# Pipelining the always-run overflow block of the layer-0 MoE through the expert loop, with stacked halves, two gather buffers, a smaller DMA scratch and one more weight slot per layer

A Trainium2 kernel in Tile, reviewed for correctness before it was run.

## The reference

~~~python
import jax, jax.numpy as jnp
from jax import lax
import numpy as np
D_MODEL = 1024
BATCH = 1
SEQ = 256
DEPTH = 2
GRID_W = 64
CTX_LEN = 256
MLA_HEADS = 8
QK_NOPE = 64
QK_ROPE = 32
V_HEAD = 64
Q_LORA = 384
KV_LORA = 256
ROPE_BASE = 10000.0
Q_BLOCK = 128
MLA_SCALE = (QK_NOPE + QK_ROPE) ** -0.5
MLSTM_HEADS = 4
MQK = 64
MV = 128
CHUNK = 64
FGATE_BIAS_LO = 3.0
FGATE_BIAS_HI = 6.0
N_GROUPS = 4
EXPERTS_PER_GROUP = 8
N_EXPERTS = N_GROUPS * EXPERTS_PER_GROUP
TOP_K_IN_GROUP = 2
D_EXPERT = 256
DEEPNORM_ALPHA = (2 * DEPTH) ** 0.25
DEEPNORM_BETA = (8 * DEPTH) ** -0.25
LN_EPS = 1e-6
IN_SIZES = (Q_LORA, KV_LORA + QK_ROPE, MLSTM_HEADS * MQK, MLSTM_HEADS * MQK,
            MLSTM_HEADS * MV, MLSTM_HEADS * MV, 4 * MLSTM_HEADS, 2 * D_MODEL)
D_IN = sum(IN_SIZES)
F32 = jnp.float32
kernel_name = 'hybrid_mla_mlstm_hmoe_dit'
def layer_norm(x, g=None, b=None):
    xf = x.astype(F32)
    mu = xf.mean(-1, keepdims=True)
    var = jnp.square(xf - mu).mean(-1, keepdims=True)
    y = (xf - mu) * lax.rsqrt(var + LN_EPS)
    if g is not None:
        y = y * g + b
    return y.astype(x.dtype)
def rms_norm(x, g):
    xf = x.astype(F32)
    y = xf * lax.rsqrt(jnp.mean(xf * xf, -1, keepdims=True) + LN_EPS) * g
    return y.astype(x.dtype)
def modulate(x, shift, scale):
    return layer_norm(x) * (1 + scale) + shift
def rope_tables(rows):
    row, col = jnp.meshgrid(jnp.arange(rows, dtype=F32), jnp.arange(GRID_W, dtype=F32), indexing='ij')
    row, col = row.reshape(-1), col.reshape(-1)
    half = QK_ROPE // 2
    inv = ROPE_BASE ** (-jnp.arange(0, half, 2, dtype=F32) / half)
    ar, ac = row[:, None] * inv, col[:, None] * inv
    ang = jnp.concatenate([ar, ar, ac, ac], axis=-1)
    ang = jnp.concatenate([jnp.zeros((CTX_LEN, QK_ROPE), F32), ang], axis=0)
    return jnp.cos(ang), jnp.sin(ang)
def apply_rope(x, cos, sin):
    a1, a2, b1, b2 = jnp.split(x, 4, axis=-1)
    rot = jnp.concatenate([-a2, a1, -b2, b1], axis=-1)
    return (x * cos + rot * sin).astype(x.dtype)
def attend(qn, qr, kn, kr, v):
    s = jnp.einsum('bqhd,bkhd->bhqk', qn, kn) + jnp.einsum('bqhr,bkr->bhqk', qr, kr)
    p = jax.nn.softmax(s.astype(F32) * MLA_SCALE, axis=-1)
    return jnp.einsum('bhqk,bkhd->bqhd', p.astype(v.dtype), v)
def mla_branch(pqd, pkv, cos, sin, w_uq, w_uk, w_uv, g_qn, g_kvn):
    B, T, _ = pqd.shape
    S = T - CTX_LEN
    q = (rms_norm(pqd, g_qn) @ w_uq).reshape(B, T, MLA_HEADS, QK_NOPE + QK_ROPE)
    qn = q[..., :QK_NOPE]
    qr = apply_rope(q[..., QK_NOPE:], cos[:, None], sin[:, None])
    ckv = rms_norm(pkv[..., :KV_LORA], g_kvn)
    kr = apply_rope(pkv[..., KV_LORA:], cos, sin)
    kn = (ckv @ w_uk).reshape(B, T, MLA_HEADS, QK_NOPE)
    v = (ckv @ w_uv).reshape(B, T, MLA_HEADS, V_HEAD)
    oc = attend(qn[:, :CTX_LEN], qr[:, :CTX_LEN], kn[:, :CTX_LEN], kr[:, :CTX_LEN], v[:, :CTX_LEN])
    nb = S // Q_BLOCK
    def blocks(a):
        return jnp.moveaxis(a[:, CTX_LEN:].reshape(B, nb, Q_BLOCK, *a.shape[2:]), 1, 0)
    ol = lax.map(lambda qs: attend(qs[0], qs[1], kn, kr, v), (blocks(qn), blocks(qr)))
    ol = jnp.moveaxis(ol, 0, 1).reshape(B, S, MLA_HEADS * V_HEAD)
    return jnp.concatenate([oc.reshape(B, CTX_LEN, MLA_HEADS * V_HEAD), ol], axis=1)
def mlstm_chunked(q, k, v, ig, lf, state):
    B, H, T, _ = q.shape
    nc = T // CHUNK
    def chunks(a):
        return jnp.moveaxis(a.reshape(B, H, nc, CHUNK, *a.shape[3:]), 2, 0)
    tril = jnp.tril(jnp.ones((CHUNK, CHUNK), bool))
    def step(carry, xs):
        C, n, m = carry
        qc, kc, vc, ic, fc = xs
        b = jnp.cumsum(fc, axis=-1)
        dlog = jnp.where(tril, b[..., :, None] - b[..., None, :] + ic[..., None, :], -jnp.inf)
        inter = b + m[..., None]
        mj = jnp.maximum(inter, dlog.max(-1))
        w = jnp.exp(dlog - mj[..., None])
        sc = jnp.exp(inter - mj)
        qk = jnp.einsum('bhjd,bhsd->bhjs', qc, kc) * w
        num = jnp.einsum('bhjs,bhsv->bhjv', qk, vc) + sc[..., None] * jnp.einsum('bhjd,bhdv->bhjv', qc, C)
        nq = qk.sum(-1) + sc * jnp.einsum('bhjd,bhd->bhj', qc, n)
        h = num / jnp.maximum(jnp.abs(nq), jnp.exp(-mj))[..., None]
        bl = b[..., -1]
        wlog = bl[..., None] - b + ic
        m_new = jnp.maximum(bl + m, wlog.max(-1))
        ws = jnp.exp(wlog - m_new[..., None])
        sd = jnp.exp(bl + m - m_new)
        C_new = sd[..., None, None] * C + jnp.einsum('bhs,bhsd,bhsv->bhdv', ws, kc, vc)
        n_new = sd[..., None] * n + jnp.einsum('bhs,bhsd->bhd', ws, kc)
        return (C_new, n_new, m_new), h
    state, h = lax.scan(step, state, tuple(chunks(a) for a in (q, k, v, ig, lf)))
    return jnp.moveaxis(h, 0, 2).reshape(B, H, T, MV), state
def mlstm_branch(pq, pk, pv, po, pg, b_gates, g_mh):
    B, T, _ = pq.shape
    def heads(a):
        return jnp.moveaxis(a.reshape(B, T, MLSTM_HEADS, -1), 1, 2).astype(F32)
    q = heads(pq) * MQK ** -0.5
    k = heads(pk)
    v = heads(pv)
    gates = jnp.moveaxis((pg.astype(F32) + b_gates.astype(F32)).reshape(B, T, 4, MLSTM_HEADS), 1, 3)
    zero = (jnp.zeros((B, MLSTM_HEADS, MQK, MV), F32),
            jnp.zeros((B, MLSTM_HEADS, MQK), F32),
            jnp.zeros((B, MLSTM_HEADS), F32))
    def direction(ig, f_pre, reverse):
        lf = jax.nn.log_sigmoid(f_pre)
        def seg(a, lo, hi):
            a = a[:, :, lo:hi]
            return jnp.flip(a, axis=2) if reverse else a
        args = (q, k, v, ig, lf)
        hc, st = mlstm_chunked(*(seg(a, 0, CTX_LEN) for a in args), zero)
        hl, _ = mlstm_chunked(*(seg(a, CTX_LEN, T) for a in args), st)
        if reverse:
            hc, hl = jnp.flip(hc, axis=2), jnp.flip(hl, axis=2)
        return jnp.concatenate([hc, hl], axis=2)
    h = direction(gates[:, 0], gates[:, 1], False) + direction(gates[:, 2], gates[:, 3], True)
    h = layer_norm(h) * g_mh.reshape(MLSTM_HEADS, 1, MV)
    h = jnp.moveaxis(h, 1, 2).reshape(B, T, MLSTM_HEADS * MV)
    return (h * jax.nn.sigmoid(po.astype(F32))).astype(pq.dtype)
def token_mixer(hc, hl, cos, sin, w_in, b_gates, w_uq, w_uk, w_uv, g_qn, g_kvn, g_mh,
                w_bo_mla, w_bo_mlstm, w_out):
    h = jnp.concatenate([hc, hl], axis=1)
    p = h @ w_in
    pqd, pkv, pq, pk, pv, po, pg, pm = jnp.split(p, np.cumsum(IN_SIZES)[:-1].tolist(), axis=-1)
    y_mla = mla_branch(pqd, pkv, cos, sin, w_uq, w_uk, w_uv, g_qn, g_kvn) @ w_bo_mla
    y_mlstm = mlstm_branch(pq, pk, pv, po, pg, b_gates, g_mh) @ w_bo_mlstm
    g_a, g_b = jnp.split(jax.nn.sigmoid(pm), 2, axis=-1)
    y = (g_a * y_mla + g_b * y_mlstm) @ w_out
    return y[:, :CTX_LEN], y[:, CTX_LEN:]
def hier_moe(h, w_rg, b_rg, w_re, b_re, w_e_gate, w_e_up, w_e_down):
    B, N, _ = h.shape
    lg = (h @ w_rg + b_rg).astype(F32)
    grp = jnp.argmax(lg, axis=-1)
    p_grp = jnp.take_along_axis(jax.nn.softmax(lg, axis=-1), grp[..., None], axis=-1)
    le = (h @ w_re + b_re).astype(F32).reshape(B, N, N_GROUPS, EXPERTS_PER_GROUP)
    le = jnp.take_along_axis(le, grp[..., None, None], axis=2)[..., 0, :]
    w_top, i_top = lax.top_k(jax.nn.softmax(le, axis=-1), TOP_K_IN_GROUP)
    w_top = w_top / w_top.sum(-1, keepdims=True) * p_grp
    eid = grp[..., None] * EXPERTS_PER_GROUP + i_top
    comb = jnp.einsum('bnk,bnke->bne', w_top, jax.nn.one_hot(eid, N_EXPERTS, dtype=F32))
    y = jnp.zeros_like(h)
    for g in range(N_GROUPS):
        sl = slice(g * EXPERTS_PER_GROUP, (g + 1) * EXPERTS_PER_GROUP)
        a = jnp.einsum('bnd,edf->bnef', h, w_e_gate[sl])
        u = jnp.einsum('bnd,edf->bnef', h, w_e_up[sl])
        hid = jax.nn.silu(a) * u * comb[..., sl, None].astype(h.dtype)
        y = y + jnp.einsum('bnef,efd->bnd', hid, w_e_down[sl])
    return y
def setup_inputs(seed: int = 0) -> dict:
    key = jax.random.key(seed)
    ks = iter(jax.random.split(key, 40))
    L, D = DEPTH, D_MODEL
    def nrm(shape, scale):
        return jax.random.normal(next(ks), shape, F32) * scale
    def gain(shape):
        return 1.0 + nrm(shape, 0.05)
    fg = jnp.linspace(FGATE_BIAS_LO, FGATE_BIAS_HI, MLSTM_HEADS, dtype=F32)
    b_gates = jnp.concatenate([nrm((L, MLSTM_HEADS), 0.1), fg + nrm((L, MLSTM_HEADS), 0.1),
                               nrm((L, MLSTM_HEADS), 0.1), fg + nrm((L, MLSTM_HEADS), 0.1)], axis=-1)
    return {
        'x': nrm((BATCH, SEQ, D), 1.0),
        'c': nrm((BATCH, D), 1.0),
        'ctx': nrm((BATCH, CTX_LEN, D), 1.0),
        'c_ctx': nrm((D,), 1.0),
        'w_ada': nrm((L, D, 6 * D), D ** -0.5),
        'b_ada': nrm((L, 6 * D), 0.1),
        'w_in': nrm((L, D, D_IN), D ** -0.5),
        'b_gates': b_gates,
        'w_uq': nrm((L, Q_LORA, MLA_HEADS * (QK_NOPE + QK_ROPE)), Q_LORA ** -0.5),
        'w_uk': nrm((L, KV_LORA, MLA_HEADS * QK_NOPE), KV_LORA ** -0.5),
        'w_uv': nrm((L, KV_LORA, MLA_HEADS * V_HEAD), KV_LORA ** -0.5),
        'g_qn': gain((L, Q_LORA)),
        'g_kvn': gain((L, KV_LORA)),
        'g_mh': gain((L, MLSTM_HEADS * MV)),
        'w_bo_mla': nrm((L, MLA_HEADS * V_HEAD, D), (MLA_HEADS * V_HEAD) ** -0.5 * DEEPNORM_BETA),
        'w_bo_mlstm': nrm((L, MLSTM_HEADS * MV, D), (MLSTM_HEADS * MV) ** -0.5 * DEEPNORM_BETA),
        'w_out': nrm((L, D, D), D ** -0.5 * DEEPNORM_BETA),
        'ln1_g': gain((L, D)),
        'ln1_b': nrm((L, D), 0.02),
        'w_rg': nrm((L, D, N_GROUPS), D ** -0.5),
        'b_rg': nrm((L, N_GROUPS), 0.01),
        'w_re': nrm((L, D, N_EXPERTS), D ** -0.5),
        'b_re': nrm((L, N_EXPERTS), 0.01),
        'w_e_gate': nrm((L, N_EXPERTS, D, D_EXPERT), D ** -0.5),
        'w_e_up': nrm((L, N_EXPERTS, D, D_EXPERT), D ** -0.5),
        'w_e_down': nrm((L, N_EXPERTS, D_EXPERT, D), D_EXPERT ** -0.5 * DEEPNORM_BETA),
        'ln2_g': gain((L, D)),
        'ln2_b': nrm((L, D), 0.02),
    }
def reference(x, c, ctx, c_ctx, w_ada, b_ada, w_in, b_gates, w_uq, w_uk, w_uv, g_qn, g_kvn, g_mh,
              w_bo_mla, w_bo_mlstm, w_out, ln1_g, ln1_b, w_rg, b_rg, w_re, b_re,
              w_e_gate, w_e_up, w_e_down, ln2_g, ln2_b):
    ROWS = x.shape[1] // GRID_W
    cos, sin = rope_tables(ROWS)
    xl, xc = x, ctx
    s_lat, s_ctx = jax.nn.silu(c), jax.nn.silu(c_ctx)
    for l in range(DEPTH):
        last = l == DEPTH - 1
        sh1l, sc1l, g1l, sh2l, sc2l, g2l = [m[:, None, :] for m in jnp.split(s_lat @ w_ada[l] + b_ada[l], 6, axis=-1)]
        sh1c, sc1c, g1c, sh2c, sc2c, g2c = jnp.split(s_ctx @ w_ada[l] + b_ada[l], 6, axis=-1)
        yc, yl = token_mixer(modulate(xc, sh1c, sc1c), modulate(xl, sh1l, sc1l), cos, sin,
                             w_in[l], b_gates[l], w_uq[l], w_uk[l], w_uv[l], g_qn[l], g_kvn[l], g_mh[l],
                             w_bo_mla[l], w_bo_mlstm[l], w_out[l])
        xl = layer_norm(DEEPNORM_ALPHA * xl + g1l * yl, ln1_g[l], ln1_b[l])
        moe_args = (w_rg[l], b_rg[l], w_re[l], b_re[l], w_e_gate[l], w_e_up[l], w_e_down[l])
        if not last:
            xc = layer_norm(DEEPNORM_ALPHA * xc + g1c * yc, ln1_g[l], ln1_b[l])
            xc = layer_norm(DEEPNORM_ALPHA * xc + g2c * hier_moe(modulate(xc, sh2c, sc2c), *moe_args),
                            ln2_g[l], ln2_b[l])
        xl = layer_norm(DEEPNORM_ALPHA * xl + g2l * hier_moe(modulate(xl, sh2l, sc2l), *moe_args),
                        ln2_g[l], ln2_b[l])
    return xl
_drawn_inputs = setup_inputs
def setup_inputs(seed=0):
    import zlib
    import numpy as np
    out = dict(_drawn_inputs(seed))
    spreads = {}
    factors = {'w_uq': 2.898,
     'w_uk': 3.654,
     'g_qn': 8.0,
     'g_kvn': 8.0,
     'g_mh': 7.329,
     'b_rg': 4.593,
     'b_re': 3.996}
    for name, (base, spread) in spreads.items():
        noise = np.random.default_rng([zlib.crc32(name.encode()), seed]).standard_normal(out[name].shape)
        drawn = base * np.exp(spread * noise) if base else spread * noise
        out[name] = __import__('jax').numpy.asarray(drawn.astype(out[name].dtype))
    for name, factor in factors.items():
        out[name] = (out[name] * factor).astype(out[name].dtype)
    return out
~~~

## The kernel before

This version passed the check below.

Parts that the change does not touch are left out, as marked.

~~~python
import math
from contextlib import ExitStack
import numpy as np
import concourse.bass as bass
import concourse.tile as tile
from concourse import mybir
F32 = mybir.dt.float32
F32R = mybir.dt.float32r
BF16 = mybir.dt.bfloat16
I32 = mybir.dt.int32
AF = mybir.ActivationFunctionType
OP = mybir.AluOpType
AX = mybir.AxisListType
D = 1024
NCTX = 256
T = 512
NT = 4
L = 2
DIN = 4272
E = 32
EPS = 1e-6
ALPHA = (2 * L) ** 0.25
SCALE = 96 ** -0.5
GUESS = float(0x5F3759DF - 2 ** 22 - 2 ** 31)
BIG = 1e30
NSTAT = 2048
C_ID, C_CAPF, C_CAPB, C_TRI, C_IOTA, C_QTAB, C_CK, C_SK, C_MISC = (
    0, 128, 256, 384, 512, 768, 1280, 1408, 1536)
M_SID, M_SGN, M_I4, M_I32, M_E64, M_T64, M_OB = 0, 1, 33, 37, 69, 101, 108
N_MISC = 128
N_CST = C_MISC + N_MISC
# ... lines 32 to 62 left out
INS = ["x", "c", "ctx", "c_ctx", "w_ada", "b_ada", "w_in", "b_gates", "w_uq", "w_uk", "w_uv", "g_qn", "g_kvn",
       "g_mh", "w_bo_mla", "w_bo_mlstm", "w_out", "ln1_g", "ln1_b", "w_rg", "b_rg", "w_re", "b_re",
       "w_e_gate", "w_e_up", "w_e_down", "ln2_g", "ln2_b"]
NA = 0
# ... lines 67 to 69 left out
IA = 0
GP = 5
class Kern:
    NW = 4
    NU = 40
    NST = 12
    NPM = 4
    UW = 516
# ... lines 78 to 86 left out
    def u(self, dt=F32, name="u"):
        return self.mp.tile([128, self.UW], dt, tag="u", name=name, bufs=self.NU)[:, 0:512]
    def st(self, dt=F32, name="st"):
        return self.cp.tile([128, 512], dt, tag="st", name=name, bufs=self.NST)
    def pm(self, dt=F32, name="pm"):
        return self.cp.tile([128, 512], dt, tag="pm", name=name, bufs=self.NPM)
    def sm(self, shape, name, dt=F32, bufs=3):
        return self.cur.tile(shape, dt, tag="sm_" + name, name=name, bufs=bufs)
    def ps(self, kind="g", dt=F32):
        return self.pp.tile([128, 512], dt, tag="ps_" + kind, name="ps_" + kind, bufs=self.PSB[kind])
    def w(self, name="w"):
        if self.half is None:
            t = self.wp.tile([128, 2048], F32, tag="W", name=name, bufs=self.NW)
# ... lines 100 to 103 left out
    def wm(self, name="w"):
# ... lines 105 to 110 left out
        return self.wp.tile([128, 2048], F32, tag="W", name=name, bufs=self.NW)
    def w2(self, name="w2"):
        return self.ep.tile([128, 2048], F32, tag="W2", name=name, bufs=self.NW2)
# ... lines 114 to 125 left out
    def sub(self, out, a, b):
        self.rr += 1
        eng = self.nc.gpsimd if self.rr % 3 == 0 else self.nc.vector
        eng.tensor_tensor(out=out, in0=a, in1=b, op=OP.subtract)
    def split_sb(self, src, name="s", weights=False):
        n = 1
        for s in src.shape[1:]:
# ... lines 133 to 135 left out
        def view(t):
            v = t[0:pn]
            if len(src.shape) == 3:
                v = v.rearrange("p (a b) -> p a b", a=src.shape[1])
            return v
        self.nc.scalar.activation(view(hi), src, AF.Copy)
        self.sub(view(lo), src, view(hi).bitcast(F32))
        return view(hi), view(lo)
    def pair(self, n, name, weights=False):
        new = self.st if weights else self.u
        if n <= 256:
            a = new(F32R, name)
            return a[:, 0:n], a[:, 256:256 + n]
        return [new(F32R, name + c)[:, 0:n] for c in "hl"]
    def split_ps(self, src, hi, lo):
        self.nc.scalar.activation(hi, src, AF.Copy)
        self.nc.vector.tensor_tensor(out=lo, in0=src, in1=hi.bitcast(F32), op=OP.subtract)
    def mm3(self, out, terms):
        n = len(terms)
        for i, (ah, al, bh, bl) in enumerate(terms):
            self.nc.tensor.matmul(out, lhsT=ah, rhs=bh, start=(i == 0), stop=False)
            self.nc.tensor.matmul(out, lhsT=ah, rhs=bl, start=False, stop=False)
            self.nc.tensor.matmul(out, lhsT=al, rhs=bh, start=False, stop=(i == n - 1))
    def ln_stats(self, xs, eps=EPS):
        nc = self.nc
        n = len(xs)
        mv, r, v, a = (self.ss_tile([128, 4 if nm == "mv" else 2], nm) for nm in ("mv", "r", "v", "a"))
        mv = mv.rearrange("p (t c) -> p t c", c=2)
        for i, x in enumerate(xs):
            st = self.ss_tile([128, 2, 6], "st")
            for h in range(2):
                nc.vector.bn_stats(st[:, h], x[:, h * 512:(h + 1) * 512])
            nc.vector.bn_aggr(mv[:, i], st)
        for i in range(n):
            c = slice(i, i + 1)
# ... lines 171 to 178 left out
    def ss_tile(self, shape, name):
        return self.cp.tile(shape, F32, tag="ln_" + name, name="ln_" + name, bufs=5)
    def affine(self, dst, src, mean, r, g, b, fast):
        nc = self.nc
        if not fast:
            nb = self.ss_tile([128, 1], "nb")
            nc.vector.scalar_tensor_tensor(nb, mean, -1.0, r, op0=OP.mult, op1=OP.mult)
        for h in range(2):
            d, x = dst[h], src[h]
            if fast:
                nc.vector.scalar_tensor_tensor(d, x, mean, g[h], op0=OP.subtract, op1=OP.mult)
                nc.vector.scalar_tensor_tensor(d, d, r, b[h], op0=OP.mult, op1=OP.add)
            else:
                nc.scalar.activation(d, x, AF.Identity, scale=r, bias=nb)
                nc.gpsimd.tensor_tensor(out=d, in0=d, in1=g[h], op=OP.mult)
                nc.vector.tensor_tensor(out=d, in0=d, in1=b[h], op=OP.add)
    def router_weights(self, l):
        nc, I = self.nc, self.I
        self.wr = wr = self.cp.tile([128, 8, 36], F32, tag="wr", name="wr", bufs=1)
        self.br = self.cp.tile([128, 36], F32, tag="br", name="br", bufs=1)
        for o, w, nm in ((0, 4, "rg"), (4, 32, "re")):
            for t, src in ((wr[:, :, o:o + w], I["w_" + nm][l].rearrange("(k p) n -> p k n", p=128)),
                           (self.br[:, o:o + w], I["b_" + nm][l].partition_broadcast(128))):
                self.tc.keep_in_program_order(nc.sync.dma_start(out=t, in_=src))
        self.lgt = self.cp.tile([128, NT, 36], F32, tag="lgt", name="lgt", bufs=1)
    def logits(self, ts, out):
        nc = self.nc
        for t in ts:
            hT = []
            for g in range(2):
                p = self.ps("ta"[t % 2])
                for k in range(4):
                    nc.tensor.transpose(p[:, k * 128:(k + 1) * 128], self.h2[t][g][:, k * 128:(k + 1) * 128], self.ident)
                hT.append(self.pm(name="h2T"))
                nc.scalar.activation(hT[g], p, AF.Copy)
            for k in range(8):
                nc.tensor.matmul(out[:, t * 36:t * 36 + 36], lhsT=hT[k // 4][:, (k % 4) * 128:(k % 4) * 128 + 128],
                                 rhs=self.wr[:, k], start=(k == 0), stop=(k == 7))
    def rows_of(self, src, name, new):
        res = []
        for h in range(2):
            t = new(name=name)
            self.nc.sync.dma_start(out=t, in_=src[h * 512:(h + 1) * 512].partition_broadcast(128))
            res.append(t)
        return res
    def halves2(self, x):
        return [x[:, 0:1024], x[:, 1024:2048]]
    def halves(self, x):
        return [x[:, 0:512], x[:, 512:1024]]
    def run(self):
        tc, nc, I = self.tc, self.nc, self.I
        with ExitStack() as ctx:
            self.cp = ctx.enter_context(tc.tile_pool(name="const", bufs=1))
            self.wp = ctx.enter_context(tc.tile_pool(name="wslots", bufs=self.NW))
            self.dp = ctx.enter_context(tc.tile_pool(name="dram", bufs=1, space=bass.MemoryType.DRAM))
            self.cur = self.cp
            self.setup()
            for l in range(L):
                self.l = l
                self.PSB = {"g": 2, "a": 3, "t": 2, "d": 1}
                self.half, self.wi = None, -1
                self.NU = 34 if l == L - 1 else 40
                with tc.tile_pool(name=f"mix{l}", bufs=1, reuse_waits="tile") as self.mp, \
                        tc.tile_pool(name=f"psx{l}", bufs=1, space=bass.MemoryType.PSUM, reuse_waits="tile") as self.pp:
                    self.cur = self.mp
                    self.mixer(l)
                if self.stop == f"mix{l}":
                    return
                self.PSB = {"g": 1, "a": 2, "t": 2, "d": 3}
                self.NW2 = 9 if l == L - 1 else 7
                self.spare = [self.X01] if l == L - 1 else []
                with tc.tile_pool(name=f"moe{l}", bufs=1, reuse_waits="tile") as self.ep, \
                        tc.tile_pool(name=f"psm{l}", bufs=1, space=bass.MemoryType.PSUM, reuse_waits="tile") as self.pp:
                    self.cur = self.ep
                    self.moe(l)
                if self.stop == f"moe{l}":
                    return
    def setup(self):
        nc, I = self.nc, self.I
        cst = self.cst = self.cp.tile([128, N_CST - C_CAPF], F32, name="cst")
        self.X01 = self.cp.tile([128, 2 * D], F32, name="X01")
        self.X = [self.X01[:, t * D:(t + 1) * D] if t < 2 else self.cp.tile([128, D], F32, name=f"X{t}") for t in range(NT)]
        self.cr = self.cp.tile([128, 2, 8], F32, name="cr")
        nc.sync.dma_start(out=self.cr[:, 0], in_=I["c_ctx"].rearrange("(p k) -> p k", k=8))
        nc.sync.dma_start(out=self.cr[:, 1], in_=I["c"].rearrange("o (p k) -> p (o k)", k=8))
        for t in range(NT):
            src = I["ctx"] if t < 2 else I["x"]
            nc.scalar.dma_start(out=self.X[t], in_=src[0, (t % 2) * 128:(t % 2) * 128 + 128, :])
            if t == 0:
                self.ident = self.cp.tile([128, 128], F32, name="ident")
                nc.scalar.dma_start(out=self.ident, in_=I["cst"][:, C_ID:C_ID + 128])
        self.capf = cst[:, C_CAPF - C_CAPF:C_CAPF - C_CAPF + 128]
        self.capb = cst[:, C_CAPB - C_CAPF:C_CAPB - C_CAPF + 128]
        self.misc = cst[:, C_MISC - C_CAPF:C_MISC - C_CAPF + N_MISC]
        self.identr = self.cp.tile([64, 64], F32R, name="identr")
        nc.scalar.activation(self.identr, self.ident[0:64, 0:64], AF.Copy)
        self.sT = self.cp.tile([128, 8, 32], F32, name="sT")
        nc.gpsimd.memset(self.sT, 0.0)
        th = self.sm([128, 2, 8], "th")
        nc.scalar.activation(th, self.cr, AF.Tanh, scale=0.5)
        nc.vector.scalar_tensor_tensor(th, th, 1.0, self.cr, op0=OP.add, op1=OP.mult)
        nc.vector.tensor_scalar(self.sT[:, :, 0:2].rearrange("p k r -> p r k"), th, 0.5, None, op0=OP.mult)
        self.h2_d = [self.dp.tile([(NT - 2 * l) * 128, D], F32, name=f"h2d{l}") for l in range(L)]
        self.ada_d = [self.dp.tile([2, 6 * D], F32, name=f"ada{l}") for l in range(L)]
        self.zeros = self.cp.tile([128, 1], F32, name="zeros")
        nc.gpsimd.memset(self.zeros, 0.0)
        self.trib = self.cp.tile([128, 128], BF16, name="trib")
        self.onesb = self.cp.tile([128, 128], BF16, name="onesb")
# ... lines 287 to 289 left out
        for l in range(L):
            bg, gq, gk = (self.cp.tile([128, w], F32, name=f"{nm}{l}") for nm, w in (("bg", 16), ("gq", 3), ("gk", 2)))
            self.bcast(bg, I["b_gates"][l])
            nc.gpsimd.dma_start(out=gq, in_=I["g_qn"][l].rearrange("(k p) -> p k", p=128))
            nc.gpsimd.dma_start(out=gk, in_=I["g_kvn"][l].rearrange("(k p) -> p k", p=128))
            self.small.append((bg, gq, gk))
        self.ss = [self.cp.tile([128, 2, 2, 8], F32, name=f"ss{l}") for l in range(L)]
    def ada(self, l, g, late=False):
        nc, I = self.nc, self.I
        wv = I["w_ada"][l].rearrange("(p k) n -> k p n", k=8)
        ps = self.ps("d")
        def bias():
            bt = self.pm(name="bada") if late else (self.u(name="bada") if first else self.w("bada")[:, 0:512])
            for c in range(4):
                a = g * 2048 + c * 512
                (nc.gpsimd if first else nc.sync).dma_start(out=bt[32 * c:32 * c + 32],
                                                            in_=I["b_ada"][l, a:a + 512].partition_broadcast(32))
            return bt
        first = l == 0 and g == 0
        bt = bias() if first else None
        for kb in range(8):
            if late:
                t = self.wm("wada")
                wt = self.halves2(t)
            else:
# ... lines 315 to 323 left out
            if kb < 7:
                yield
        bt = bias() if bt is None else bt
        nc.vector.tensor_tensor(out=bt, in0=ps, in1=bt, op=OP.add)
        if g == 0:
            self.ada_cols(l, bt)
        for r in range(2):
            dst = self.ada_d[l][r:r + 1, g * 2048:g * 2048 + 2048].rearrange("o (c n) -> (o c) n", c=4)
            (nc.gpsimd if l else nc.sync).dma_start(out=dst, in_=bt[r:128:32])
        yield
    def ada_cols(self, l, o):
        nc = self.nc
        p = self.ps("t")
        for j in range(4):
            nc.tensor.transpose(p[:, j * 128:(j + 1) * 128], o[:, j * 128:(j + 1) * 128], self.ident)
        pv = p.rearrange("p (j w c r) -> p j w c r", j=4, w=2, c=2)
        for r in range(2):
            for w in range(2):
                nc.vector.tensor_scalar(self.ss[l][:, r, w].rearrange("p (c j) -> p j c", c=2), pv[:, :, w, :, r],
                                        float(w), None, op0=OP.add)
    def ada_row(self, l, r, w):
        return self.ada_d[l][r, w * D:(w + 1) * D]
    def bcast(self, dst, row):
        self.nc.gpsimd.dma_start(out=dst, in_=row.partition_broadcast(128))
    @staticmethod
    def drain(g):
        for _ in g:
            pass
# ... lines 352 to 356 left out
    def weave(main, steps, fills):
        done = [0.0] * len(fills)
        for i in range(steps):
            next(main, None)
            for j, (g, n) in enumerate(fills):
                want = n * (i + 1) / steps
                while done[j] < want:
                    done[j] += 1
                    next(g, None)
    def load_cols(self, src, c0, n, extra=None):
        nk = src.shape[0] // 128
        tot = n + (extra[1] if extra else 0)
        kt = 1024 // tot
        kt = 4 if kt >= 4 else kt
        sv = src.rearrange("(k p) n -> p k n", p=128)
        res = []
        for k in range(0, nk, kt):
            v = self.w("wc")[:, 0:kt * tot].rearrange("p (k n) -> p k n", k=kt)
            for o, c, m in [(0, c0, n)] + ([(n, *extra)] if extra else []):
                self.nc.sync.dma_start(out=v[:, :, o:o + m], in_=sv[:, k:k + kt, c:c + m])
            res.append(v)
        return res
    def wsplit(self, vs, cols=None):
# ... lines 380 to 390 left out
    def mixer(self, l):
        tc, nc, I = self.tc, self.nc, self.I
        last = l == L - 1
        QT = [2, 3] if last else [0, 1, 2, 3]
# ... lines 395 to 399 left out
        hh = mp.tile([128, 8, 512], F32R, tag="hT", name="hTh", bufs=2)
        hl = mp.tile([128, 8, 512], F32R, tag="hT", name="hTl", bufs=2)
# ... lines 402 to 443 left out
        if l == 0:
# ... lines 445 to 449 left out
            for k in range(8):
# ... lines 451 to 463 left out
                for t in range(NT):
# ... lines 465 to 467 left out
                    nc.tensor.matmul(o, lhsT=hl[:, k, ts], rhs=wkr[k][0], start=False, stop=(k == 7))
        def tm(v, toks, ws=None):
            ws = ws or self.wsplit(v)
            n = v[0].shape[2]
# ... lines 472 to 491 left out
        GN = 2 * l
# ... lines 493 to 501 left out
        V1 = [mp.tile([128, self.UW], F32, tag="u", name="v1", bufs=self.NU).rearrange("p (a b) -> p a b", a=NT)
# ... lines 503 to 576 left out
        A = self.mla_setup(l, QT, qd, kd, krg[:, :, 0:32])
# ... lines 578 to 604 left out
        LR = 16 - 16 * l
# ... lines 606 to 623 left out
        wh = mp.tile([128, 8, 512], F32R, tag="hT", name="woh", bufs=2)
        wl = mp.tile([128, 8, 512], F32R, tag="hT", name="wol", bufs=2)
# ... lines 626 to 633 left out
        def project(t, h):
            hs = slice(h * 512, h * 512 + 512)
            s = slice((t - QT[0]) * 128, (t - QT[0]) * 128 + 128)
            X = self.X[t][:, hs]
# ... lines 638 to 742 left out
    def mlstm(self, l, QT, gates, mq, mk, V1, tpo, out):
# ... lines 744 to 751 left out
        P = {}
# ... lines 753 to 852 left out
    def mla_setup(self, l, QT, qd, kd, kr):
# ... lines 854 to 859 left out
        S = {}
# ... lines 861 to 953 left out
        PT = {}
        def soft(h):
            for grp in ([0, 1], [2], [3]):
# ... lines 957 to 969 left out
                P = self.u(name="P")
# ... lines 971 to 975 left out
                for i in range(ng):
                    nc.vector.tensor_scalar(P[:, i * nk:i * nk + nk], P[:, i * nk:i * nk + nk], su[:, i:i + 1], None,
                                            op0=OP.mult)
                    for kt in range(nk // 128):
                        pt[h, kt, grp[i]] = P[:, i * nk + kt * 128:i * nk + kt * 128 + 128]
        def turn(h):
            for kts in ([0], [1], [2, 3]) if nqt == 4 else ([0, 1], [2, 3]):
                tp = self.ps("t")
# ... lines 984 to 1026 left out
    def route(self, l, QT):
# ... lines 1028 to 1030 left out
        V = nc.vector
# ... lines 1032 to 1087 left out
        V.tensor_copy(rk, p[:, 0:c0 + 32].rearrange("p (t c) -> p t c", c=32))
        ov = self.pm(name="ov")[:, 0:224].rearrange("p (a b) -> p a b", a=32)
        V.tensor_tensor(out=ov, in0=rk[:, n, :, None].to_broadcast([128, 32, 7]),
                        in1=misc[:, M_T64:M_T64 + 7][:, None, :].to_broadcast([128, 32, 7]), op=OP.is_gt)
        nov = red("rnov", ov, OP.add)
        cum = sm([128, 32], "rcum", bufs=1)
        V.tensor_tensor_scan(cum, nov, self.zeros.to_broadcast([128, 32]), 0.0, op0=OP.add, op1=OP.add)
        base = tt("rbase", cum, nov, OP.subtract)
        V.tensor_scalar(base, base, 64.0, float(NSTAT - 64), op0=OP.mult, op1=OP.add)
        V.tensor_tensor(out=base, in0=base, in1=misc[:, M_E64:M_E64 + 32], op=OP.subtract)
        rt = self.pm(name="rt")[:, 0:64 * n].rearrange("p (c t e) -> p c t e", c=2, t=n)
        r, bb = sm([128, 2, n], "rr", bufs=1), sm([128, 2, n], "rb", bufs=1)
        V.tensor_tensor(out=rt, in0=oh, in1=rk[:, None, 0:n].to_broadcast([128, 2, n, 32]), op=OP.mult)
        V.tensor_reduce(out=r, in_=rt, axis=AX.X, op=OP.add)
        rt = self.pm(name="rt")[:, 0:64 * n].rearrange("p (c t e) -> p c t e", c=2, t=n)
        V.tensor_tensor(out=rt.rearrange("p c t e -> p (c t) e"), in0=oh.rearrange("p c t e -> p (c t) e"),
                        in1=base[:, None, :].to_broadcast([128, 2 * n, 32]), op=OP.mult)
# ... lines 1105 to 1110 left out
    def route_rows(self, l, q, cum, n):
        nc, sm, misc, V = self.nc, self.sm, self.misc, self.nc.vector
        rows = self.ep.tile([128, 4, n * 128], F32, tag="rows", name="rows", bufs=1)
        for c in range(4):
            p = self.ps("t")
            for i in range(n):
                nc.tensor.transpose(p[:, i * 128:(i + 1) * 128], q[:, c, i:i + 1].to_broadcast([128, 128]), self.ident)
            if c < 2:
                V.tensor_scalar(rows[:, c, 0:n * 128], p[:, 0:n * 128], misc[:, M_SID:M_SID + 1], None, op0=OP.subtract)
            else:
                nc.scalar.activation(rows[:, c, 0:n * 128], p[:, 0:n * 128], AF.Copy)
        eo = self.pm(name="eo").rearrange("p (a b) -> p a b", a=16)
        V.tensor_tensor(out=eo, in0=cum[:, None, :].to_broadcast([128, 16, 32]),
                        in1=misc[:, M_OB:M_OB + 16][:, :, None].to_broadcast([128, 16, 32]), op=OP.is_le)
# ... lines 1125 to 1127 left out
        idx = sm([128, 16], "ridx", I32, bufs=1)
        V.tensor_scalar(idx, eb, misc[:, M_SID:M_SID + 1], float(l * E * 128), op0=OP.add, op1=OP.add)
        cnt = sm([1, 1], "rcnt", I32, bufs=1)
        V.tensor_copy(cnt, cum[0:1, 31:32])
        return rows, idx, cnt
    def moe(self, l):
        tc, nc, I, sm, ep = self.tc, self.nc, self.I, self.sm, self.ep
        last = l == L - 1
        QT = [2, 3] if last else [0, 1, 2, 3]
        n = len(QT)
        N = n * 128
        kinds = sorted(set(t // 2 for t in QT))
        q, cum = self.route(l, QT)
        g2 = {}
        for r in kinds:
            g2[r] = self.rows_of(self.ada_row(l, r, 5), "g2",
                                 lambda name: ep.tile([128, 512], F32, tag="g2", name=name, bufs=n))
            for x in g2[r]:
                nc.vector.tensor_scalar(x, x, 1.0 / ALPHA, None, op0=OP.mult)
        we = [I[nm].rearrange("l e (p k) n -> (l e p) (k n)", p=128) for nm in ("w_e_gate", "w_e_up", "w_e_down")]
        def load(es):
            res = {}
            for c in range(2):
                for e in es:
                    wt = self.wm("we")
                    r0 = (l * E + e) * 128
                    for i in range(2):
# ... lines 1155 to 1159 left out
        def load_down(es, by_cols):
            res = {}
            wt = {e: self.wm("we") for e in es}
            for c in range(2):
                for e in es:
# ... lines 1165 to 1174 left out
            return res
        def load_indexed(ob, new=None):
            def part(dst, i, o):
                nc.gpsimd.indirect_dma_start(out=dst, out_offset=None, in_=we[i],
                                             in_offset=bass.IndirectOffsetOnAxis(ap=idx[:, ob:ob + 1], axis=0),
                                             element_offset=o)
            W, Wd = {}, {}
            if new is None:
                for k in range(8):
                    wt = self.st(name="wx")
                    for i in range(2):
                        part(wt[:, i * 256:i * 256 + 256], i, k * 256)
                    W[0, k] = wt.rearrange("p (g n) -> p g n", g=2)
                for c in range(2):
                    for h in range(2):
                        Wd[0, c, h] = self.st(name="wx")
                        part(Wd[0, c, h], 2, c * 1024 + h * 512)
                return W, Wd
            for c in range(2):
                wt = new("wx")
                for i in range(2):
                    part(wt[:, i * 1024:i * 1024 + 1024], i, c * 1024)
                wv = wt.rearrange("p (g k n) -> p g k n", g=2, k=4)
                for k in range(4):
                    W[0, 4 * c + k] = wv[:, :, k]
            wt = new("wx")
            for c in range(2):
                part(wt[:, c * 1024:c * 1024 + 1024], 2, c * 1024)
                for h in range(2):
                    Wd[0, c, h] = wt[:, c * 1024 + h * 512:c * 1024 + h * 512 + 512]
            return W, Wd
        iot = ep.tile([128, N], F32, name="iot")
        for i in range(n // 2):
            nc.gpsimd.tensor_scalar(iot[:, i * 256:i * 256 + 256], self.cst[:, C_IOTA - C_CAPF:C_IOTA - C_CAPF + 256],
                                    256.0 * (i - 2), None, op0=OP.add)
        xrs = [ep.tile([128, D], F32, tag=f"xr{i}", name="xr", bufs=1) for i in range(3)]
        for x in xrs:
            nc.gpsimd.memset(x, 0.0)
        xi = [0]
        def gather(tok, m, x=None):
            ti = sm([128, 1], "ti", I32)
            if x is None:
                x = xrs[xi[0] % 3]
                xi[0] += 1
            nc.vector.tensor_scalar(ti, tok, 512.0, None, op0=OP.add)
            nc.gpsimd.indirect_dma_start(out=x[0:m], out_offset=None, in_=self.h2_d[l],
                                         in_offset=bass.IndirectOffsetOnAxis(ap=ti[0:m], axis=0),
                                         bounds_check=N - 1, oob_is_err=False)
            return x
        def turn(x, m):
            xs = ep.tile([128, 8, 128], F32, tag="xs", name="xs", bufs=2)
            xv = x.rearrange("s (p k) -> s k p", k=8)
            for h in range(2):
                p = self.ps("t")
                for k in range(4):
                    nc.tensor.transpose(p[:, k * 128:k * 128 + m], xv[0:m, 4 * h + k], self.ident[0:m, 0:m])
                pv = p.rearrange("p (a b) -> p a b", a=4)[:, :, 0:m]
                nc.scalar.activation(xs[:, 4 * h:4 * h + 4, 0:m], pv, AF.Copy)
            return xs
        def place(s0):
            Pm = ep.tile([128, N], F32R, tag="pmr", name="pmr", bufs=3)
            a = self.pm(name="pa")
            nc.vector.tensor_scalar(a[:, 0:N], rows[:, 0, 0:N], float(s0), None, op0=OP.is_equal)
            nc.vector.scalar_tensor_tensor(Pm[:, 0:N], rows[:, 1, 0:N], float(s0), a[:, 0:N], op0=OP.is_equal, op1=OP.add)
            return Pm
        def who(s0, sfx=""):
            o = []
            for nm, by in (("tk", lambda c: iot[:, 0:N]), ("ws", lambda c: rows[:, 2 + c, 0:N])):
                v = sm([128, 3], nm + sfx, bufs=1 if sfx else 4)
                for c in range(2):
                    b_ = self.pm(name="pb")
                    nc.vector.scalar_tensor_tensor(b_[:, 0:N], rows[:, c, 0:N], float(s0), by(c),
                                                   op0=OP.is_equal, op1=OP.mult, accum_out=v[:, c:c + 1])
                nc.vector.tensor_tensor(out=v[:, 2:3], in0=v[:, 0:1], in1=v[:, 1:2], op=OP.add)
                o.append(v[:, 2:3])
            return o
        def up(xs, W, ne, ws):
            m = 64 * ne
            p = self.ps("g")
            for k in range(8):
                for e in range(ne):
                    nc.tensor.matmul(p[64 * e:64 * e + 64], lhsT=xs[:, k, 64 * e:64 * e + 64], rhs=W[e, k],
                                     start=(k == 0), stop=(k == 7))
            si = sm([128, 256], "si", bufs=2)
            nc.scalar.activation(si[0:m], p[0:m, 0:256], AF.Silu)
            nc.vector.scalar_tensor_tensor(si[0:m], si[0:m], ws[0:m], p[0:m, 256:512], op0=OP.mult, op1=OP.mult)
            return si
        def hidden(si, ne):
            m = 64 * ne
            t = self.ps("t")
            for c in range(2):
                nc.tensor.transpose(t[:, c * 128:c * 128 + m], si[0:m, c:256:2], self.ident[0:m, 0:m])
            hT_ = sm([128, 2, 128], "hidT", bufs=2)
            nc.scalar.activation(hT_[:, :, 0:m], t[:, 0:256].rearrange("p (c s) -> p c s", c=2)[:, :, 0:m], AF.Copy)
            return hT_
        def down(hT_, W, ne):
            m = 64 * ne
            yh, yl = ([self.st(F32R, nm) for h in range(2)] for nm in ("yh", "yl"))
            for h in range(2):
                p = self.ps("a")
                for c in range(2):
                    for e in range(ne):
                        nc.tensor.matmul(p[64 * e:64 * e + 64], lhsT=hT_[:, c, 64 * e:64 * e + 64],
                                         rhs=W[e, c, h],
                                         start=(c == 0), stop=(c == 1))
                self.split_ps(p[0:m], yh[h][0:m], yl[h][0:m])
            return yh, yl
        def combine(parts, sums=None):
            for i, t in enumerate(QT):
                for h in range(2):
                    hs = slice(h * 512, h * 512 + 512)
                    p = self.ps("d")
                    for j, (Pm, yh, yl, m) in enumerate(parts):
                        lt = Pm[0:m, i * 128:i * 128 + 128]
                        nc.tensor.matmul(p, lhsT=lt, rhs=yh[h][0:m], start=(j == 0), stop=False)
                        nc.tensor.matmul(p, lhsT=lt, rhs=yl[h][0:m], start=False, stop=(j == len(parts) - 1))
                    a = self.pm(name="acc") if sums else ep.tile([128, 512], F32, tag="acc", name="acc", bufs=2)
                    nc.vector.tensor_tensor(out=a, in0=p, in1=g2[t // 2][h], op=OP.mult)
                    X = self.X[t][:, hs]
                    if sums:
                        nc.vector.scalar_tensor_tensor(X, a, 1.0, X, op0=OP.mult, op1=OP.add,
                                                       accum_out=sums[t][:, h:h + 1])
                    else:
                        nc.gpsimd.tensor_tensor(out=X, in0=X, in1=a, op=OP.add)
                    yield
        def stats(X, nm, eps):
            v, a, r = (self.ss_tile([128, 2], x) for x in "var")
            q, v, a, r = v[:, 1:2], v[:, 0:1], a[:, 0:1], r[:, 0:1]
            xi[0] += 1
            nc.scalar.activation(xrs[xi[0] % 3], X, AF.Square, bias=nm, accum_out=q)
            nc.vector.tensor_scalar(v, q, 0.5 / D, 0.5 * eps, op0=OP.mult, op1=OP.add)
            self.newton(r, v, a)
            return r
        def extra(ob, new=None):
            W, Wd = load_indexed(ob, new)
            tok, ws = who(NSTAT + 64 * ob, "" if new else "x")
            xs = turn(gather(tok, 64, None if new else xrs[2]), 64)
            yh, yl = down(hidden(up(xs, W, 1, ws), 1), Wd, 1)
            self.drain(combine([(place(NSTAT + 64 * ob), yh, yl, 64)]))
        done = []
        hid = None
        comb = iter(())
        def finish(hid):
            hT_, j = hid
            Pm = place(128 * j)
            yh, yl = down(hT_, load_down([2 * j, 2 * j + 1], j == E // 2 - 1), 2)
            done.append((Pm, yh, yl, 128))
        rows, idx, cnt = self.route_rows(l, q, cum, n)
        def fetch(j):
            tok, ws = who(128 * j)
            return ws, gather(tok, 128)
        got = {0: fetch(0)}
        eng = mybir.EngineType
        nov = nc.values_load(cnt[0:1, 0:1], engines=(eng.PE, eng.Activation, eng.DVE, eng.Pool), min_val=0, max_val=16)
        o0, om = (0, 8) if last else (1, 16)
        def more(ob):
            with tc.If(nov > ob):
                extra(ob)
                if ob + 1 < om:
                    more(ob + 1)
        more(o0)
        got[1] = fetch(1)
        with tc.manual_schedule(engines={eng.PE}):
            xs = turn(got[0][1], 128)
            for j in range(E // 2):
                W = load([2 * j, 2 * j + 1])
                ws, _ = got.pop(j)
                si = up(xs, W, 2, ws)
                if j + 2 < E // 2:
                    got[j + 2] = fetch(j + 2)
                if hid:
                    finish(hid)
                if j + 1 < E // 2:
                    xs = turn(got[j + 1][1], 128)
                if len(done) == 2 or last and done and j == E // 2 - 1:
                    self.drain(comb)
                    comb = combine(done)
                    done = []
                for _ in range(n):
                    next(comb, None)
                hid = hidden(si, 2), j
                if j == 3:
                    self.drain(comb)
                    if not last:
                        extra(0, self.wm)
        finish(hid)
        ln2 = self.wm("ln2")
        for i, nm in enumerate(("ln2_g", "ln2_b")):
            nc.sync.dma_start(out=ln2[:, i * D:i * D + D], in_=I[nm][l].partition_broadcast(128))
        lg, lb = ln2[:, 0:D], ln2[:, D:2 * D]
        self.drain(comb)
        sums = {t: sm([128, 3], "sum", bufs=n) for t in QT}
        comb = combine(done, sums)
        for t in QT:
            for h in range(2):
                next(comb)
            X = self.X[t]
            nm, s2 = self.ss_tile([128, 4], "mv")[:, 0:1], sums[t][:, 2:3]
            nc.vector.tensor_scalar(nm, sums[t][:, 0:1], sums[t][:, 1:2], -1.0 / D, op0=OP.add, op1=OP.mult)
            r = stats(X, nm, EPS / ALPHA ** 2)
            nc.vector.scalar_tensor_tensor(X, X, nm, lg, op0=OP.add, op1=OP.mult)
            if last:
                for h in range(2):
                    hs = slice(h * 512, h * 512 + 512)
                    nc.vector.scalar_tensor_tensor(X[:, hs], X[:, hs], r, lb[:, hs], op0=OP.mult, op1=OP.add)
                    nc.sync.dma_start(out=self.out[0, (t - 2) * 128:(t - 1) * 128, hs], in_=X[:, hs])
                continue
            nc.vector.scalar_tensor_tensor(X, X, r, lb, op0=OP.mult, op1=OP.add, accum_out=s2)
            self.dump(f"x2_{l}_{t}", X)
            nm, nb = self.ss_tile([128, 4], "mv")[:, 0:1], self.ss_tile([128, 1], "nb")
            nc.vector.tensor_scalar(nm, s2, -1.0 / D, None, op0=OP.mult)
            r = stats(X, nm, EPS)
            nc.vector.tensor_tensor(out=nb, in0=nm, in1=r, op=OP.mult)
            self.nlx[t] = (r, nb)
        if not last:
            self.drain(self.ada(1, 1, True))
            self.half = None
def kernel(**inputs):
    import concourse.bacc as bacc
    from concourse.bass_utils import run_bass_kernel_spmd as _run
    nc = bacc.Bacc("TRN2", target_bir_lowering=False, num_devices=1)
    arrays, I = {}, {}
    allin = {n: np.ascontiguousarray(inputs[n]) for n in INS}
    allin["cst"] = const_table()
    for n, a in allin.items():
        arrays[f"in_{n}"] = a
        I[n] = nc.dram_tensor(f"in_{n}", a.shape, mybir.dt.from_np(a.dtype), kind="ExternalInput").ap()
    out = nc.dram_tensor("out_0", (1, 256, D), F32, kind="ExternalOutput").ap()
    with tile.TileContext(nc, schedule_with_timeline_sim=True) as tc:
        Kern(tc, I, out).run()
    r = _run(nc, [arrays], core_ids=[0])
    return r.results[0]["out_0"]
~~~

## The change

In layer 0, the first overflow block always runs. Instead of running as one serial piece after expert pair 3, it is now spread over trips 1, 3 and 4: gather early, up-projection, then down-projection, and its scatter joins the next combine. Gate and up products sit on partitions 0–63 and 64–127 of one bank. The high and low parts of the result are stacked the same way, so one matmul against a doubled placement matrix replaces two. The regular gathers rotate over two buffers, leaving the third to the overflow block, and a smaller DMA scratch pays for one more 8 KiB weight slot in each layer.

~~~diff
--- before.py
+++ after.py
@@ -244,9 +244,9 @@
                     self.mixer(l)
                 if self.stop == f"mix{l}":
                     return
                 self.PSB = {"g": 1, "a": 2, "t": 2, "d": 3}
-                self.NW2 = 9 if l == L - 1 else 7
+                self.NW2 = 10 if l == L - 1 else 8
                 self.spare = [self.X01] if l == L - 1 else []
                 with tc.tile_pool(name=f"moe{l}", bufs=1, reuse_waits="tile") as self.ep, \
                         tc.tile_pool(name=f"psm{l}", bufs=1, space=bass.MemoryType.PSUM, reuse_waits="tile") as self.pp:
                     self.cur = self.ep
@@ -1213,9 +1213,9 @@
         xi = [0]
         def gather(tok, m, x=None):
             ti = sm([128, 1], "ti", I32)
             if x is None:
-                x = xrs[xi[0] % 3]
+                x = xrs[xi[0] % 2]
                 xi[0] += 1
             nc.vector.tensor_scalar(ti, tok, 512.0, None, op0=OP.add)
             nc.gpsimd.indirect_dma_start(out=x[0:m], out_offset=None, in_=self.h2_d[l],
                                          in_offset=bass.IndirectOffsetOnAxis(ap=ti[0:m], axis=0),
@@ -1285,10 +1285,12 @@
                     hs = slice(h * 512, h * 512 + 512)
                     p = self.ps("d")
                     for j, (Pm, yh, yl, m) in enumerate(parts):
                         lt = Pm[0:m, i * 128:i * 128 + 128]
-                        nc.tensor.matmul(p, lhsT=lt, rhs=yh[h][0:m], start=(j == 0), stop=False)
-                        nc.tensor.matmul(p, lhsT=lt, rhs=yl[h][0:m], start=False, stop=(j == len(parts) - 1))
+                        end = j == len(parts) - 1
+                        nc.tensor.matmul(p, lhsT=lt, rhs=yh[h][0:m], start=(j == 0), stop=(end and yl is None))
+                        if yl is not None:
+                            nc.tensor.matmul(p, lhsT=lt, rhs=yl[h][0:m], start=False, stop=end)
                     a = self.pm(name="acc") if sums else ep.tile([128, 512], F32, tag="acc", name="acc", bufs=2)
                     nc.vector.tensor_tensor(out=a, in0=p, in1=g2[t // 2][h], op=OP.mult)
                     X = self.X[t][:, hs]
                     if sums:
@@ -1300,9 +1302,9 @@
         def stats(X, nm, eps):
             v, a, r = (self.ss_tile([128, 2], x) for x in "var")
             q, v, a, r = v[:, 1:2], v[:, 0:1], a[:, 0:1], r[:, 0:1]
             xi[0] += 1
-            nc.scalar.activation(xrs[xi[0] % 3], X, AF.Square, bias=nm, accum_out=q)
+            nc.scalar.activation(xrs[xi[0] % 2], X, AF.Square, bias=nm, accum_out=q)
             nc.vector.tensor_scalar(v, q, 0.5 / D, 0.5 * eps, op0=OP.mult, op1=OP.add)
             self.newton(r, v, a)
             return r
         def extra(ob, new=None):
@@ -1310,8 +1312,51 @@
             tok, ws = who(NSTAT + 64 * ob, "" if new else "x")
             xs = turn(gather(tok, 64, None if new else xrs[2]), 64)
             yh, yl = down(hidden(up(xs, W, 1, ws), 1), Wd, 1)
             self.drain(combine([(place(NSTAT + 64 * ob), yh, yl, 64)]))
+        class First:
+            def ask(o):
+                o.tok, o.ws = who(NSTAT, "x")
+                o.x = gather(o.tok, 64, xrs[2])
+            def place(o):
+                o.P = ep.tile([128, N], F32R, tag="pmx", name="pmx", bufs=1)
+                s = sm([128, 1], "s0x", bufs=1)
+                for i in range(2):
+                    nc.gpsimd.memset(s[64 * i:64 * i + 64], float(NSTAT - 64 * i))
+                a = self.pm(name="pa")
+                nc.vector.tensor_scalar(a[:, 0:N], rows[:, 0, 0:N], s, None, op0=OP.is_equal)
+                nc.vector.scalar_tensor_tensor(o.P, rows[:, 1, 0:N], s, a[:, 0:N], op0=OP.is_equal, op1=OP.add)
+            def up(o):
+                W, o.Wd = o.w
+                xs = turn(o.x, 64)
+                p = self.ps("a")
+                for k in range(8):
+                    for i in range(2):
+                        nc.tensor.matmul(p[64 * i:64 * i + 64, 0:256], lhsT=xs[:, k, 0:64], rhs=W[0, k][:, i],
+                                         start=(k == 0), stop=(k == 7))
+                o.si = sm([128, 256], "si", bufs=2)
+                nc.scalar.activation(o.si[0:64], p[0:64, 0:256], AF.Silu)
+                nc.vector.tensor_scalar(o.si[0:64], o.si[0:64], o.ws[0:64], None, op0=OP.mult)
+                nc.vector.tensor_copy(o.si[64:128], p[64:128, 0:256])
+            def down(o):
+                t = self.ps("t")
+                for c in range(2):
+                    nc.tensor.transpose(t[:, c * 128:c * 128 + 128], o.si[:, c:256:2], self.ident)
+                tv = t[:, 0:256].rearrange("p (c g s) -> p c g s", c=2, g=2)
+                hT_ = sm([128, 2, 128], "hidT", bufs=2)[:, :, 0:64]
+                nc.scalar.activation(hT_, tv[:, :, 0], AF.Copy)
+                nc.vector.tensor_tensor(out=hT_, in0=tv[:, :, 1], in1=hT_, op=OP.mult)
+                o.y = [self.st(F32R, "yx") for h in range(2)]
+                for h in range(2):
+                    p = self.ps("a")
+                    for c in range(2):
+                        for i in range(2):
+                            nc.tensor.matmul(p[64 * i:64 * i + 64], lhsT=hT_[:, c], rhs=o.Wd[0, c, h],
+                                             start=(c == 0), stop=(c == 1))
+                    y = o.y[h]
+                    nc.scalar.activation(y, p, AF.Copy)
+                    nc.vector.tensor_tensor(out=y[64:128], in0=p[64:128], in1=y[64:128].bitcast(F32), op=OP.subtract)
+                return o.P, o.y, None, 128
         done = []
         hid = None
         comb = iter(())
         def finish(hid):
@@ -1335,29 +1380,34 @@
         more(o0)
         got[1] = fetch(1)
         with tc.manual_schedule(engines={eng.PE}):
             xs = turn(got[0][1], 128)
+            fb = None if last else First()
             for j in range(E // 2):
                 W = load([2 * j, 2 * j + 1])
                 ws, _ = got.pop(j)
                 si = up(xs, W, 2, ws)
                 if j + 2 < E // 2:
                     got[j + 2] = fetch(j + 2)
                 if hid:
                     finish(hid)
+                if fb and j == 1:
+                    fb.ask()
+                if fb and j == 4:
+                    done.append(fb.down())
                 if j + 1 < E // 2:
                     xs = turn(got[j + 1][1], 128)
-                if len(done) == 2 or last and done and j == E // 2 - 1:
+                if len(done) >= 2 or last and done and j == E // 2 - 1:
                     self.drain(comb)
                     comb = combine(done)
                     done = []
                 for _ in range(n):
                     next(comb, None)
+                if fb and j == 3:
+                    fb.w = load_indexed(0, self.wm)
+                    fb.place()
+                    fb.up()
                 hid = hidden(si, 2), j
-                if j == 3:
-                    self.drain(comb)
-                    if not last:
-                        extra(0, self.wm)
         finish(hid)
         ln2 = self.wm("ln2")
         for i, nm in enumerate(("ln2_g", "ln2_b")):
             nc.sync.dma_start(out=ln2[:, i * D:i * D + D], in_=I[nm][l].partition_broadcast(128))
@@ -1391,9 +1441,9 @@
             self.half = None
 def kernel(**inputs):
     import concourse.bacc as bacc
     from concourse.bass_utils import run_bass_kernel_spmd as _run
-    nc = bacc.Bacc("TRN2", target_bir_lowering=False, num_devices=1)
+    nc = bacc.Bacc("TRN2", target_bir_lowering=False, num_devices=1, dynamic_dma_scratch_size=4096)
     arrays, I = {}, {}
     allin = {n: np.ascontiguousarray(inputs[n]) for n in INS}
     allin["cst"] = const_table()
     for n, a in allin.items():
~~~

## The check

The check is the build for the chip, then a run in the instruction-level simulator with its race detector on. The run must end, and the outputs must be finite and agree with the reference within bounds. The ways it can end:

A. it passes
B. a data race: two accesses to the same memory (SBUF, PSUM or DRAM) that nothing orders, a PSUM bank conflict among them
C. a semaphore race: a wait that different increments can meet, or an increment or clear that is not ordered with a wait and can change what the wait sees
D. deadlock or hang: instructions wait on each other for ever, whether the build finds the cycle, the simulator stops, or the run times out
E. NaN or inf turns up in an output or on the way
F. wrong values: finite, but they differ from the reference by more than the check allows
G. a read of memory that was never written or still holds another tile's data, or an access out of bounds
H. the build refuses the kernel: no space, an operand or instruction that the hardware rules do not allow, or a check of the builder such as low-precision accumulation
I. the chip stops the program with an error

## The review, before the run

**Gather buffers.** `x = xrs[xi[0] % 2]` gives pair j buffer j%2. At trip j, `fetch(j + 2)` overwrites the buffer last read by the `turn` of pair j, which is issued at trip j-1 (before the loop for j=0). Two buffers are enough. `xrs[2]` is written by the conditional blocks and by `ask`, and is read by `turn(o.x, 64)` at trip 3. It is a persistent, zeroed tile, so rows skipped by the bounds check hold finite data. Their weight is zero.

**`st` slots (12), the tightest count.**
- At trip 4, d2 and d3 hold 8 and `yx` adds 2, so 10 are live during the three-part combine.
- At trip 5, `finish` for pair 4 wants 4 and only 2 are free. The split of h=0 takes those two, and h=1 waits.
- PE does not wait with it, because `down` has already written both `a` banks. PE goes on to `turn`, then to the last four combine steps. Those need only `d`, `acc` and y tiles that are already written.
- After step (t=3, h=0) two slots of d2 come free. The next use of `a` is at trip 6. There is no cycle.

**Other rotating tiles.**
- `pmr` (3): d2, d3 and d4 fit, because the overflow block uses its own `pmx`.
- `si` (2): `o.si` and si4 are the live pair. si3 ends at `hidden` in trip 3.
- `hidT` (2): the overflow tile takes the slot of pair 2. Pair 3's is read by `finish` before `hidden` of pair 4.
- `xs` (2): the overflow tile takes the slot freed by `up` of pair 3 and is consumed before `turn` of pair 5.
- `tkx`/`wsx` (1): the conditional blocks come first, and `ask` is the last user.
- Weight slots: from `load_indexed` to the reading of `o.Wd` there are 3+4+2 = 9 tiles, against 4+8 slots.

**PSUM groups.** `p[64 * i:64 * i + 64, 0:256]` opens two interleaved groups in one bank. They lie on quadrants 0–1 and 2–3, and the Trainium skill's PSUM page says groups in different quadrants of a bank are independent. The old `up` with `ne=2` does the same. In combine, the last part has `yl is None`, so its only matmul carries `stop`. `start` stays on j=0.

**Bank sharing between engines.** ScalarE reads `p[0:64]` while VectorE copies `p[64:128]`, with no data dependence between them. They touch different quadrants, which the PSUM page reports as clean, and the framework tracks banks besides. In `down`, the subtraction depends on ScalarE's copy.

**Placement.** `rows` holds slot minus partition. Scalars 2048 and 1984 make partitions p and p+64 both match slot 2048+p. So `o.P` selects the high row and the low row, and their sum is y.

**Layouts.** `W[0, k][:, i]` is a contiguous 256-column gate or up slice. The two transposes fill `t[:, 0:256]` completely. `tv[:, :, 0]` is the weighted silu and `tv[:, :, 1]` is up. The product has one PSUM input. All 128 partitions of `o.si` are written.

**Numerics.** The lower half is rounded, then replaced in place by p minus the rounded value, also written as F32R. This is the old split with its parts stacked. Adding the block in the same PSUM sum only changes the order of addition.

**Space.** The scratch goes from the 16 KiB carveout to 4 KiB and frees 12 KiB. Layer 0 spends 8 KiB on W2, 2 KiB on `pmx` and a sliver on `s0x`. Layer 1 spends 8 KiB. Both fit if the earlier version fitted.

**Least trust: `dynamic_dma_scratch_size=4096`.** At 16 bytes per descriptor, a 4 KiB ring per engine holds 256 at most. The largest visible Pool transfer by count is `gq`, with 128·3 = 384 four-byte runs, or 24 per engine over 16 engines. The row gathers have 128 rows, or 8 per engine. That fits, unless the builder counts per transfer rather than per engine, or a hidden Pool transfer is much finer.

**Names.** Methods of `First` named `place`, `up` and `down` do not shadow the outer functions, since a class body is not an enclosing scope.

Chances: A 86%, B 2%, C 1%, D 3%, E 1%, F 2%, G 1%, H 3%, I 1%.
Forecast: A

## The result

The version passed the check. It also gave the right result on a Trainium2 chip.

## Which parts matter

Each of these was run through the same check:

- the change without its part at lines 1304 to 1304 (from `nc.scalar.activation(xrs[xi[0] % 3], X, AF.Square, bias=nm, accum_out=`) of the kernel before: passed the check

## Why

The version passed, and it also gave the right result on a chip. One part was tested alone: with line 1304 left at `xrs[xi[0] % 3]`, the check still passes. That output of `stats` is scratch, written after the last `turn` of its layer, so any of the three buffers serves. The slips below are worked out from the code and were not run.

**Gather buffers.** `fetch(j + 2)` at trip j refills buffer j % 2. That buffer's last reader is the `turn` of pair j, traced at trip j-1 or, for j = 0, before the loop. `xrs[2]` is therefore free for `ask`. With `% 3` kept in `gather`, pair 2 would sit in `xrs[2]` from trip 0. `ask` at trip 1 would overwrite up to 64 of its rows, because it is traced before `xs = turn(got[j + 1][1], 128)`. The outcome would be ordered but wrong data.

**When the block joins the combine.** At trip 4, `finish` makes `done` two long and `fb.down()` makes it three. `if len(done) >= 2` starts the combine at once.

With the old `== 2` the length would never match again in layer 0:
- Pairs 2 and 3 and the block would keep 10 of the 12 `st` slots.
- At trip 5, pair 4 would evacuate h=0 into the last two slots. Its h=1 would stay in the second `a` bank.
- At trip 6, pair 5's h=1 matmul would need that bank. PE follows program order in the loop, and the combine whose matmuls would free the slots also sums the pairs still to come: each of its steps holds one of the three `d` banks until the last pair's part is in, and there are more steps than banks.
- That is a cycle.

As written, the combine takes four steps at trip 4 and four at trip 5. At trip 5 PE writes both `a` banks, then `turn`, then those last four steps, before it next needs `a` at trip 6. The waiting evacuation is on other engines, whose ready work may be reordered.

**The doubled placement matrix.** The block's rows 64–127 hold low parts of the same 64 slots. `nc.gpsimd.memset(s[64 * i:64 * i + 64], float(NSTAT - 64 * i))` gives 2048 and 1984, so partitions p and p+64 both match slot 2048+p. One constant for all partitions would send the low parts to the slots of the next block.

**Stacked products.** Gate and up go to `p[64 * i:64 * i + 64, 0:256]`, so each group starts in its own two quadrants of the bank. Side by side in columns on the same partitions, each with its own start, the second start would make the first group lose its k=0 term.

The two halves lie on different partitions until the transpose. They meet after it, as `tv[:, :, 0]` and `tv[:, :, 1]`.

**High and low parts.** Both halves of `y` come from matmuls with the same operands, one set per half. `nc.scalar.activation(y, p, AF.Copy)` rounds all of it. The subtraction then reads and replaces `y[64:128]` in place. The data dependence orders the two.

**Stop flag.** The overflow block is last in `parts` and has no `yl`. `stop=(end and yl is None)` puts the stop on its only matmul.

**Space.** The scratch cut frees 12 KiB per partition if the default is the 16 KiB carveout and 4096 counts bytes per partition. Layer 0 spends 8 KiB on the W2 slot, 2 KiB on `pmx` and a little on `s0x`.

The evidence does not settle whether the kernel would fit without the scratch cut, how little scratch would suffice, or how the left-out `wm` shares its slots. No run separates the overflow schedule from the other edits.

## On a chip

The Trainium skill's page on debugging hangs names too many descriptors for the SBUF carveout on the Pool queue as a cause of hangs, so a smaller `dynamic_dma_scratch_size` touches a limit that nothing shown says the simulator models. Here the version also gave the right result on a Trainium2 chip. That shows 4096 was enough for that run, and nothing shown tells the margin.

## The review in hindsight

The forecast was right. The deciding step was the `st` count: 10 slots live at trip 4, two free for pair 4 at trip 5, and then the remark that "PE does not wait with it, because `down` has already written both `a` banks". A count of slots alone would have reached 14 against 12 and suggested a deadlock. Following PE's order to the next use of `a` closed it. The placement arithmetic with 2048 and 1984 closed one way to wrong values.

At least two edits got no line of their own. The review assumed the three-part combine starts at trip 4 and did not name `if len(done) >= 2`, on which its slot count rests. It also passed over `stats`, where the run with line 1304 left as before shows that either modulus passes.

The scratch estimate, "a 4 KiB ring per engine holds 256", used a ring layout that no line above gives. The review marked it as the place of least trust, which was fair.

## What to carry to other kernels

When a serial block is spread over the trips of a pipelined loop, count each rotating tag again at the trip where most tiles are live. Where the count exceeds the slots, follow the in-order engine to see whether it reaches the readers that free them. Check every condition that tests a list's exact length once another producer can append to that list. A fixed buffer taken out of a rotation is safe only if the rotation no longer reaches it while it holds data still to be read. When halves are stacked on partitions, check the selector values for each half.
